# A change to a kernel

A Trainium2 kernel in raw Bass. Each change is traced through the code before it is run; then its result is given, and at the end why.

## The inputs

From the reference program:

~~~python
D_MODEL = 1024
BATCH = 1
SEQ = 512
DEPTH = 2
CHUNK = 64
N_MIXERS = 2
HEAD_DIM_GDN = 128
N_HEADS_GDN = D_MODEL // HEAD_DIM_GDN
GDN_DIM = N_HEADS_GDN * HEAD_DIM_GDN
CONV_K = 4
HEAD_DIM_FOX = 64
N_HEADS_FOX = D_MODEL // HEAD_DIM_FOX
FOX_DIM = N_HEADS_FOX * HEAD_DIM_FOX
Q_BLOCK = 128
N_GROUPS = 4
EXPERTS_PER_GROUP = 8
TOP_K = 2
D_EXPERT = D_MODEL // 4
EPS = 1e-6
kernel_name = 'hybrid_gdn_fox_hmoe_adaln'
_drawn_inputs = setup_inputs
def setup_inputs(seed: int = 0) -> dict:
    key = jax.random.key(seed)
    ks = jax.random.split(key, 24)
    nrm = lambda k, shape, s: jax.random.normal(k, shape, jnp.float32) * s
    n_a = (DEPTH + 1) // N_MIXERS
    n_b = DEPTH // N_MIXERS
    gdn_in = 4 * GDN_DIM + 2 * N_HEADS_GDN
    fox_in = 4 * FOX_DIM + N_HEADS_FOX
    dt = jnp.exp(jax.random.uniform(ks[7], (n_a, N_HEADS_GDN), jnp.float32,
                                    minval=math.log(1e-3), maxval=math.log(1e-1)))
    return {
        'x': nrm(ks[0], (BATCH, SEQ, D_MODEL), 1.0),
        'c': nrm(ks[1], (BATCH, D_MODEL), 1.0),
        'ada_w': nrm(ks[2], (DEPTH, D_MODEL, 6 * D_MODEL), 0.5 * D_MODEL ** -0.5),
        'ada_b': nrm(ks[3], (DEPTH, 6 * D_MODEL), 0.02),
        'gdn_w_in': nrm(ks[4], (n_a, D_MODEL, gdn_in), D_MODEL ** -0.5),
        'gdn_conv': nrm(ks[5], (n_a, CONV_K, 3 * GDN_DIM), CONV_K ** -0.5),
        'gdn_a_log': jnp.log(jax.random.uniform(ks[6], (n_a, N_HEADS_GDN), jnp.float32, minval=1.0, maxval=16.0)),
        'gdn_dt_bias': dt + jnp.log(-jnp.expm1(-dt)),
        'gdn_norm': 1.0 + nrm(ks[8], (n_a, HEAD_DIM_GDN), 0.02),
        'gdn_w_out': nrm(ks[9], (n_a, GDN_DIM, D_MODEL), GDN_DIM ** -0.5),
        'fox_w_in': nrm(ks[10], (n_b, D_MODEL, fox_in), D_MODEL ** -0.5),
        'fox_b_f': 3.0 + nrm(ks[11], (n_b, N_HEADS_FOX), 0.5),
        'fox_q_norm': 1.0 + nrm(ks[12], (n_b, HEAD_DIM_FOX), 0.02),
        'fox_k_norm': 1.0 + nrm(ks[13], (n_b, HEAD_DIM_FOX), 0.02),
        'fox_w_out': nrm(ks[14], (n_b, FOX_DIM, D_MODEL), FOX_DIM ** -0.5),
        'moe_w_group': nrm(ks[15], (DEPTH, D_MODEL, N_GROUPS), D_MODEL ** -0.5),
        'moe_b_group': nrm(ks[16], (DEPTH, N_GROUPS), 0.01),
        'moe_w_router': nrm(ks[17], (DEPTH, D_MODEL, N_GROUPS * EXPERTS_PER_GROUP), D_MODEL ** -0.5),
        'moe_b_router': nrm(ks[18], (DEPTH, N_GROUPS * EXPERTS_PER_GROUP), 0.01),
        'moe_w_gate_up': nrm(ks[19], (DEPTH, N_GROUPS, EXPERTS_PER_GROUP, D_MODEL, 2 * D_EXPERT), D_MODEL ** -0.5),
        'moe_w_down': nrm(ks[20], (DEPTH, N_GROUPS, EXPERTS_PER_GROUP, D_EXPERT, D_MODEL), D_EXPERT ** -0.5),
        'final_norm': 1.0 + nrm(ks[21], (D_MODEL,), 0.02),
    }
def setup_inputs(seed=0):
    import zlib
    import numpy as np
    out = dict(_drawn_inputs(seed))
    spreads = {}
    factors = {'gdn_norm': 6.449,
     'fox_b_f': 21.624,
     'fox_q_norm': 33.433,
     'fox_k_norm': 30.823,
     'moe_b_group': 30.096,
     'moe_b_router': 26.563,
     'final_norm': 7.515}
    for name, (base, spread) in spreads.items():
        noise = np.random.default_rng([zlib.crc32(name.encode()), seed]).standard_normal(out[name].shape)
        drawn = base * np.exp(spread * noise) if base else spread * noise
        out[name] = __import__('jax').numpy.asarray(drawn.astype(out[name].dtype))
    for name, factor in factors.items():
        out[name] = (out[name] * factor).astype(out[name].dtype)
    return out
~~~

## The kernel

This version passes the check below. Parts that the changes do not touch are left out, as marked.

~~~python
from contextlib import ExitStack
import numpy as np
import concourse.bass as bass
from concourse import mybir
F32 = mybir.dt.float32
F32R = mybir.dt.float32r
I32 = mybir.dt.int32
ALU = mybir.AluOpType
ACT = mybir.ActivationFunctionType
AX_X = mybir.AxisListType.X
P = 128
T, D = 512, 1024
NT, KD = T // P, D // P
H = 8
NG, EPG = 4, 8
NE = NG * EPG
DE = 256
CONV = 4
LEVELS = 7
EPS = 1e-6
ADA_W = 256
ADA_FIRST = 8
ADA_PER_HEAD = 8
ADA_HEADS = 5
PIECES = ((), (0, 1), (2,), (3,), (4, 5), (6,), (7,))
NEG = -1e30
WO = 3 * NT
MIX_W = 16 * H // 2 + 16
C = 64
# ... lines 30 to 32 left out
FIRST = 5
# ... lines 34 to 36 left out
def expert_plan():
    g = len(GROUPS)
    items, rank_at = [(p,) for p in range(FIRST)], list(range(FIRST))
    base, cap = [C * e for e in range(FIRST)] + [0] * (NE - FIRST), [C] * FIRST + [0] * (NE - FIRST)
    for n, b in enumerate(GROUPS):
        at = FIRST + 4 * n
        big, low, one = FIRST + b, FIRST + 2 * g - 1 + 2 * n, FIRST + g + n
        rank_at += [big, low, low + 1]
        base[big], cap[big] = C * len(items), C * BIG[b]
# ... lines 46 to 63 left out
class Link:
    def __init__(self, eng, sem, passed=None):
        self.eng, self.sem, self.base, self.k, self.passed = eng, sem, 0, 0, passed
    def __call__(self, ins):
        self.k += 1
        ins.then_inc(self.sem, 1)
        self.eng.wait_ge(self.sem, self.base + self.k)
# ... lines 71 to 74 left out
        self.base, self.k = i * per + self.start, 0
    def leave(self, n):
        assert self.k == self.per, f"links per iteration: {self.k}"
        self.base, self.k = self.start + n * self.per, 0
# ... lines 79 to 83 left out
def build(nc, x, rows, ada_w, ada_b, gdn_w, gdn_ab, gdn_a_log, gdn_dt_bias, gdn_w_out,
          fox_w, fox_f, fox_b_f, fox_w_out, moe_rout_w, moe_rout_b, moe_w_gate_up, moe_w_down, final_norm, out):
    ctx = ExitStack()
    with ctx:
        def sb(name, shape, dt=F32):
            return ctx.enter_context(nc.sbuf_tensor(name, shape, dt))
# ... lines 90 to 97 left out
        ada_rows = nc.dram_tensor("ada_rows", (12, 4, ADA_W), F32, kind="Internal").ap()
        ada_row = lambda i: ada_rows[i:i + 1].rearrange("a j c -> a (j c)")
        h_rows = [nc.dram_tensor(f"h_rows{i}", (T, D), F32, kind="Internal").ap() for i in range(2)]
        x_rows = nc.dram_tensor("x_rows", (T, D), F32, kind="Internal").ap()
        cum_rows = nc.dram_tensor("cum_rows", (2 * H, T), F32, kind="Internal").ap()
        y_rows = [nc.dram_tensor(f"y_rows{i}", (4 * T, D // 2), F32, kind="Internal").ap() for i in range(2)]
        x_at = sb_next()
        X = sb("X", [P, NT, D])
        hT_at = sb_next()
        hT = sb("hT", [P, KD, T])
        wr_at = sb_next()
        Wr = sb("Wr", [P, 4, KD, 512])
        hHi = sb_over(x_at, "hHi", [P, KD, T])
        hLo = sb_over(hT_at, "hLo", [P, KD, T])
# ... lines 112 to 114 left out
        shift_scale = sb("shift_scale", [P, 2, D])
        shiftB, scaleB = shift_scale[:, 0, :], shift_scale[:, 1, :]
        gateB = sb("gateB", [P, D])
        ident = sb("ident", [P, P])
        ones = sb("ones", [P, P])
        upto = sb("upto", [P, P])
        before = sb("before", [P, P])
        halves = sb("halves", [P, P])
        negmask = sb("negmask", [P, LEVELS, P])
# ... lines 124 to 129 stand in the diff
        bfb = sb("bfb", [P, 2 * H])
        routB = sb("routB", [P, 2, NG + NE])
        routW = sb("routW", [P, 2, KD, NG + NE])
        modq = sb("modq", [P, 2, 2, KD])
        abW = sb("abW", [P, KD, 2 * H])
        fW = sb("fW", [P, KD, 2 * H])
        taps = sb("taps", [P, 3 * CONV])
        iota_i = sb("iota_i", [P, NE], I32)
        iota_e = sb("iota_e", [P, NE])
# ... lines 139 to 144 stand in the diff
        ss = sb("ss", [P, NT])
        rstd = sb("rstd", [P, NT])
        eps_c = sb("eps_c", [P, 4])
        plan = sb("plan", [P, 3, NE])
# ... lines 149 to 152 left out
        class Carve:
            def __init__(self, at=0):
                self.at = at
            def __call__(self, *shape, dt=None):
                n = int(np.prod(shape))
                v = arena[:, self.at:self.at + n]
                self.at += n
                assert self.at <= AR, self.at
# ... lines 161 to 169 left out
        after_ot = cv.at
        cv = Carve(after_ot)
        hrow = [cv(D) for _ in range(2)]
        sq_junk = cv(D)
        ymul = cv(512)
        def first_item(a):
            rows_of = lambda slot: Wr[:, slot].rearrange("p k n -> p (k n)")
            return (rows_of(1), rows_of(3), arena, Dr[:].rearrange("p s n -> p (s n)"))[a // 2][:, (a % 2) * 2048:(a % 2) * 2048 + 2048]
# ... lines 178 to 187 left out
        XiT, Pp = cv(T), cv(T)
        nt = [None] + [cv(T) for _ in range(LEVELS - 1)]
        vnew = cv(2, P)
        S = cv(P)
# ... lines 192 to 256 left out
        sidx = cv(4, 1, dt=I32)
        gidx_i = cv(4, 1, dt=I32)
        hT_rows = hT[:].rearrange("p k t -> p (k t)")
# ... lines 260 to 264 left out
        Y = [arena[:, a:a + NT * D].rearrange("p (n d) -> p n d", n=NT) for a in (0, 8 * D)]
        PS = [ctx.enter_context(nc.psum_tensor(f"PS{i}", [P, 512], F32)) for i in range(8)]
        consts = sem("consts")
        small_in, small2_in = sem("small_in"), sem("small2_in")
        x_in = sem("x_in")
        cols_ps = sem("cols_ps")
        cols_ok = cols_ps
        modq_in = sem("modq_in")
        act_setup = sem("act_setup")
# ... lines 274 to 276 left out
        ada_first = sems("ada_first", ADA_FIRST // 2)
        ada_part, first_rows_ok = sem("ada_part"), sem("first_rows_ok")
        h_mod, ab_ps = sem("h_mod"), sem("ab_ps")
        ada_ps, ada_rowok = sem("ada_ps"), sem("ada_rowok")
        ada_out = sems("ada_out", 2)
        bc_in = sem("bc_in")
        gate_in = sem("gate_in")
        mix_w = sems("mix_w", 2)
# ... lines 285 to 291 stand in the diff
        x_out = sem("x_out")
        proj_ps = sem("proj_ps")
        ev_pj = sem("ev_pj")
        conv_ok = sem("conv_ok")
# ... lines 296 to 315 left out
        y_in = ada_first
        slots_ps = sem("slots_ps")
        fin_ok = sem("fin_ok")
        M = {n: sem(f"moe_{n}") for n in ("xt_ps", "xt", "gu_ps", "sg", "ac", "at_ps", "at", "dn_ps", "yo", "cp_g", "cp_s")}
# ... lines 320 to 329 left out
        over = lambda ap: ap.unsqueeze(2).to_broadcast([P, NT, P])
        @block.sync
        def _(sp):
            pairs = [0, 0]
            def load(dst, src, s, slow=False):
                sp.dma_start(dst, src, allow_slow_non_contiguous=slow).then_inc(s, 16)
            def ada_load(item, q, slot):
                load(Dr[:, slot, :], ada_w[item, q], ada_in[slot])
            def bias_load(item, s):
                load(ada_bias[0:97:32, item % 2, :], ada_b[item], s)
            def section_loads(w, h, slot, s):
                load(Wr[:, slot].rearrange("p k n -> p (k n)"), w[ds(h, 1)].rearrange("a p n -> p (a n)"), s)
# ... lines 342 to 352 stand in the diff
            load(dtb[:], gdn_dt_bias[0].partition_broadcast(P), small2_in)
            load(bfb[:], fox_b_f[0].partition_broadcast(P), small2_in)
            load(fW[:], fox_f, small2_in)
            load(routB[:], moe_rout_b.partition_broadcast(P), small2_in)
            load(routW[:], moe_rout_w, small2_in)
            sp.wait_ge(ada_ps, 2)
            section_loads(gdn_w, 1, 1, mix_w[1])
            def expert_load(i, e, slot):
                load(up_rows[slot], moe_w_gate_up[i, ds(e, 1)].rearrange("a p n -> p (a n)"), moe_w[slot])
            def down_load(i, e, slot):
                load(down_w[slot], moe_w_down[i, ds(e, 1)].rearrange("a p n -> p (a n)"), moe_d[slot])
            def ada_loads(d, parts):
# ... lines 365 to 378 stand in the diff
            def head_load(h, slot):
                sp.wait_ge(proj_ps, (h - 1) * 4)
                section_loads(gdn_w, h, slot, mix_w[slot])
            def out_load(w, nh, slot, s):
                load(Wr[:, slot].rearrange("p k n -> p (k n)"), w[nh], s)
            def after_projection(layer):
                sp.wait_ge((proj_ps, fpj_ps)[layer], 4 * H)
                out_load((gdn_w_out, fox_w_out)[layer], 1, 1, mix_w[1])
                if layer == 0:
                    load(X[:], x.rearrange("a (n p) d -> p (a n) d", p=P), x_in)
                else:
                    sp.wait_ge(x_out, 16 * NT)
                    load(X[:], x_rows.rearrange("(n p) d -> p n d", p=P), x_in)
# ... lines 392 to 397 left out
            for d in range(H - 2):
                head_load(d + 2, d % 2)
                if d < ADA_HEADS:
                    ada_loads(d, range(2, ADA_PER_HEAD))
                if d + 1 < ADA_HEADS:
# ... lines 403 to 405 left out
            def sublayer_rows(layer):
                for s in range(2):
                    if layer == 0:
                        sp.wait_ge(ada_out[s], 16 * ADA_HEADS)
# ... lines 410 to 423 left out
            def experts(i):
                m = M
                B = i * NI
                if i == 0:
                    sp.wait_ge(ada_part, ADA_PER_HEAD * ADA_HEADS)
# ... lines 429 to 512 left out
            def bias_rows(p):
                after(sp, cbt_ok, p * 2)
                load(cbS.rearrange("p a t -> p (a t)"),
                     cum_rows[ds(p * 2, 2), :].rearrange("a t -> (a t)").partition_broadcast(P), cb_in)
            sp.wait_ge(decay_dve, 7)
            load(cum_rows, cumn[0:2 * H, :], cum_out)
# ... lines 519 to 531 left out
            load(shiftB, final_norm.partition_broadcast(P), bc_in)
            combine_load(1)
            for n in range(NT):
                sp.wait_ge(fin_ok, n + 1)
                load(out[0, n * P:n * P + P, :], X[:, n, :], x_out)
            sp.wait_ge(x_out, 2 * 16 * NT)
        @block.tensor
        def _(pe):
            pairs = [0, 0]
            mm = nc.tensor.matmul
# ... lines 542 to 550 stand in the diff
                    hT_ready(phase, n - 2)
                for k in range(KD):
                    last = tr(PS[2 + 2 * (n % 2) + k // 4][:, (k % 4) * P:(k % 4) * P + P],
                              hrow[n % 2][:, k * P:k * P + P], ident[:])
                last.then_inc(n_tr, 1)
# ... lines 556 to 558 left out
            def narrow(phase, tiles, w, width):
                for n in tiles:
                    hT_ready(phase, n)
                    if phase % 2 and n == 0:
                        pe.wait_ge(r_pos, 4 * (phase // 2) + 1)
                    for k in range(KD):
                        last = mm(PS[6][:, n * width:(n + 1) * width], tile(hT[:, k, :], n), w[:, k, :],
# ... lines 566 to 572 stand in the diff
                    for j in range(4):
                        last = mm(bank[32 * j:32 * j + 32, 0:ADA_W], cact[:, 2 * q + kk:2 * q + kk + 1].to_broadcast([P, 32]),
# ... lines 575 to 600 stand in the diff
                return mm(out_ap, a_lo, b_hi, start=False, stop=(k == KD - 1))
            def project(s, slot, a, b):
                for f in range(a, b):
                    m, k = f // KD, f % KD
                    if m == 0:
                        if isinstance(s, int) and s < 2:
                            pe.wait_ge(w_lo_pool, KD * s + k + 1)
                        else:
                            pe.wait_ge(w_lo, (s - 2) * KD + (k + 1))
                    if m == 0 and isinstance(s, int) and s == 0:
                        pe.wait_ge(h_lo, k + 1)
                    if k == 0:
                        n = s * 4 + (m - 1)
                        after(pe, ev_pj, n)
                    last = mm3(PS[m % 2][:], Whi[:, slot * KD + k, m * P:m * P + P], Wlo[:, slot * KD + k, m * P:m * P + P],
# ... lines 616 to 622 stand in the diff
            def ada_parts(d, parts):
                for r in parts:
                    slot = r % 2
                    if r == 4:
                        after(pe, ot_ok, d)
                    pe.wait_ge(ada_in[slot], (d * 6 + (2, 3, 5, 6)[r // 2]) * 16 if slot == 0 else (d * 4 + (r // 2 + 1)) * 16)
                    quarters((PS[2], PS[7])[r // 4], Dr[:, slot, :], r % 4).then_inc(ada_part, 1)
            def ada_stored(d):
                if isinstance(d, int):
                    return 2 * min(d, ADA_HEADS)
                return d * 2
            def front(d):
                pe.wait_ge(row_ok, d + 1)
                after(pe, ada_rowok, ada_stored(d))
                for n in range(NT):
                    last = mm(tile(PS[2], n), lah[:, n:n + 1].to_broadcast([P, P]), upto[:], start=True, stop=True)
                last.then_inc(gb_ps, 1)
                pe.wait_ge(sq_ok, d * 2 + 1)
                for n in range(NT):
                    last = tr(tile(PS[3], n), tile(qkv[1], n), ident[:])
                last.then_inc(k_ps, 1)
                for n in range(NT):
                    last = mm(PS[4 + n // 2][:, (n % 2) * 256:(n % 2) * 256 + 256].rearrange("p (m t) -> p m t", m=2),
# ... lines 646 to 648 left out
            def delta(d, fill, par, more=True):
                with_ada = not isinstance(d, int) or d < ADA_HEADS
# ... lines 651 to 689 left out
                pe.wait_ge(lv_ok, (d + 1) * (2 * LEVELS - 3))
# ... lines 691 to 720 left out
                mm(PS[6][:], ones[:], osq, start=True, stop=True).then_inc(sso_ps, 1)
# ... lines 722 to 748 left out
            def out_projection(layer, w_sem, ready, ready_n):
# ... lines 750 to 755 left out
                base = layer * WO
                for nh in range(2):
                    pe.wait_ge(w_sem[nh], (layer + 1) * MIX_W)
                    for n in range(NT):
                        u = nh * NT + n
                        if u >= 2:
                            pe.wait_ge(wo_ok, base + u - 1)
# ... lines 763 to 780 left out
            def experts(i):
# ... lines 782 to 799 left out
                def gate_up_parts(out_bank, rows_t, w):
                    for k in range(KD):
                        at = rows_t[:, k % 4, C * (k // 4):C * (k // 4) + C]
# ... lines 803 to 811 left out
                def gate_up_two(out_bank, rows_t, ws):
                    for k in range(KD):
                        for g in range(2):
                            for b in range(2):
                                at = C * (k // 4) + 32 * b
# ... lines 817 to 819 left out
                def down_two(out_bank, act_t, ws):
                    for k in range(2):
                        for g in range(2):
                            for b in range(2):
                                at = C * k + 32 * b
# ... lines 825 to 843 left out
                def turn_act(e):
                    pe.wait_ge(m["ac"], B + e + 1)
                    tr(tile(PS[4], 0), ac[e % 2], ident[:]).then_inc(m["at_ps"], 1)
                def down(e):
                    u = e % 2
                    pe.wait_ge(m["at"], B + e + 1)
# ... lines 850 to 879 left out
                with pe.If(n_p > 0):
                    with pe.Fori(0, n_p) as j:
# ... lines 882 to 889 left out
                        for u in range(2):
                            pe.wait_ge(more_dve, jj * 6 + (u + 3))
                            tr(tile(PS[4], 0), ac[u], ident[:]).then_inc(more_pe, 1)
# ... lines 893 to 915 left out
            def project_pair(p, slot, a, b):
                for f in range(a, b):
# ... lines 918 to 920 left out
                    if m == 0 and isinstance(p, int) and p == 0:
                        pe.wait_ge(h_lo, KD + k + 1)
# ... lines 923 to 928 left out
            def attend(p, fill):
                pe.wait_ge(fev, p * 4 + 2)
                mm(PS[7][:], halves[:], sqr[0], start=True, stop=True).then_inc(fs_ps, 1)
                mm(PS[5][:], halves[:], sqr[1], start=True, stop=True).then_inc(fs_ps, 1)
# ... lines 933 to 974 left out
            for k in range(KD + 2):
                if k < KD:
                    mm(PS[6][:, (NT - 1) * 2 * H:NT * 2 * H], tile(hT[:, k, :], NT - 1), fW[:, k, :],
                       start=(k == 0), stop=(k == KD - 1)).then_inc(ab_ps, 1)
# ... lines 979 to 994 left out
        def _(act):
# ... lines 996 to 1010 left out
            def h_parts(phase):
                act.wait_ge(n_h, 4 * phase + NT)
                if phase:
                    act.wait_ge(x_out, 16 * NT)
                act.wait_ge(n_tb, 4 * phase + NT)
                act.wait_ge(n_ta, 4 * phase + NT)
                for k in range(KD):
                    cp(hHi[:, k, :], hT[:, k, :]).then_inc(h_hi, 1)
            def rstd_tile(phase, n):
                link(A(sq_junk, X[:, n, :], ACT.Square, accum_out=ss[:, n:n + 1]))
                rsqrt(rstd[:, n:n + 1], ss[:, n:n + 1], 1.0 / D, 0.0, ss[:, n:n + 1]).then_inc(n_rs, 1)
# ... lines 1022 to 1034 left out
            def take_tile(phase, n):
                act.wait_ge(n_tr, 4 * phase + n + 1)
                if phase == 2:
                    for k in range(4):
                        ins = A(hT[:, k, n * P:n * P + P], PS[2 + 2 * (n % 2)][:, k * P:k * P + P], ACT.Identity,
                                bias=modc[:, 0, k:k + 1], scale=modc[:, 1, k:k + 1])
                    ins.then_inc(n_ta, 1)
                    return
# ... lines 1043 to 1049 stand in the diff
            act.wait_ge(x_in, 16)
            for n in range(NT):
                rstd_tile(0, n)
                if n > 0:
                    take_tile(0, n - 1)
# ... lines 1055 to 1058 left out
            for k in range(KD):
                act.wait_ge(h_mod, k + 1)
                cp(hHi[:, k, :], hT[:, k, :]).then_inc(h_hi, 1)
            act.wait_ge(small2_in, 16 * 6)
            link(A(nega[:], nega[:], ACT.Exp))
            nc.scalar.mul(nega[:], nega[:], -1.0).then_inc(act_setup, 1)
# ... lines 1065 to 1079 left out
            def delta(d, s, take, par, w_n=None):
# ... lines 1081 to 1097 left out
                for l in range(1, LEVELS):
                    act.wait_ge(p_ps, d * 6 + l)
                    cp(Pp, PS[4][:]).then_inc(p_ok, 1)
# ... lines 1101 to 1137 left out
            def ada_item(d, i):
                if not isinstance(d, int) or d < ADA_HEADS:
                    act.wait_ge(ada_rowok, d * 2 + (i + 1))
                    act.dma_start(ada_rows[ds(d * 2 + (2 + i), 1)].rearrange("a j c -> (a j) c"), ada_acc[0:97:32, i, :]).then_inc(ada_out[i], 16)
# ... lines 1142 to 1161 left out
            def experts(i):
# ... lines 1163 to 1173 left out
                def act_turned(e, u):
# ... lines 1175 to 1177 left out
                    cp(acT[u], PS[4][:, 0:P]).then_inc(m["at"], 1)
# ... lines 1179 to 1284 left out
        def _(dve):
            pairs = [0, 0]
            TT, TS, STT = nc.vector.tensor_tensor, nc.vector.tensor_scalar, nc.vector.scalar_tensor_tensor
            link = Link(dve, dve_link)
# ... lines 1289 to 1306 stand in the diff
            def h_tile(phase, n):
                dve.wait_ge(n_rs, 4 * phase + n + 1)
                if n >= 2:
                    if phase % 2:
# ... lines 1311 to 1315 left out
            def take_tile(phase, n):
                dve.wait_ge(n_tr, 4 * phase + n + 1)
                if phase == 2:
                    for k in range(4):
                        ins = TS(hT[:, 4 + k, n * P:n * P + P], PS[3 + 2 * (n % 2)][:, k * P:k * P + P],
                                 modc[:, 1, 4 + k:5 + k], modc[:, 0, 4 + k:5 + k], ALU.mult, ALU.add)
                    ins.then_inc(n_tb, 1)
                    return
                cpv(hT[:, 4:8, n * P:n * P + P], PS[3 + 2 * (n % 2)][:].rearrange("p (k j) -> p k j", k=4)).then_inc(n_tb, 1)
            for n in range(NT):
                dve.wait_ge(n_rs, n + 1)
                if n >= 2:
                    dve.wait_ge(n_tr, n - 1)
                TS(hrow[n % 2], X[:, n, :], rstd[:, n:n + 1], None, ALU.mult).then_inc(n_h, 1)
# ... lines 1330 to 1353 stand in the diff
            link(TT(hn(t_ab), ab[:, :, 0:H], dtb[:].unsqueeze(1).to_broadcast([P, NT, H]), ALU.add))
            link(TS(t_ab2, t_ab, -1.0, None, ALU.mult))
            TT(t_ab2, t_ab2, t_ab, ALU.min)
            cpv(hn(beta), ab[:, :, H:2 * H]).then_inc(decay_dve, 1)
            dve.wait_ge(decay_act, 1)
            link(STT(out=la, in0=t_ab, scalar=0.0, in1=t_ab2, op0=ALU.max, op1=ALU.add))
            dve.wait_ge(act_setup, 2)
            link(TT(hn(la), hn(la), nega[:].unsqueeze(1).to_broadcast([P, NT, H]), ALU.mult))
            link(TS(beta, beta, 1.0, None, ALU.add))
            nc.vector.reciprocal(beta, beta).then_inc(decay_dve, 1)
            dve.wait_ge(decay_ps, 1)
            link(cpv(gc, PS[5][:, 0:32]))
            link(cpv(egl, PS[5][:, 32:64]))
            TT(kdecay, egl, gc, ALU.subtract).then_inc(decay_dve, 1)
            dve.wait_ge(decay_act, 2)
            TS(nbeg, nbeg, -1.0, None, ALU.mult).then_inc(decay_dve, 1)
# ... lines 1370 to 1372 left out
            def conv(s, m, taps_now=range(CONV)):
                src = cin[m % 2]
                for j in taps_now:
                    tap = taps[:, j * 3 + m:j * 3 + m + 1]
                    if j == 0:
                        dve.wait_ge(row_ok, s + 1)
                        dve.wait_ge(ev_pj, s * 4 + (m + 1))
                        link(TS(qkv[m], src[:, 0:T], tap, None, ALU.mult))
# ... lines 1381 to 1393 left out
            def ada_item(d, i):
                dve.wait_ge(ada_part, d * ADA_PER_HEAD + 4 * (i + 1))
                after(dve, ada_out[i], d * 16)
                TT(ada_acc[:, i, :], (PS[2], PS[7])[i][:, 0:ADA_W], ada_bias[:, i, :], ALU.add).then_inc(ada_rowok, 1)
# ... lines 1398 to 1401 left out
            def delta(d, s, par, split=True):
# ... lines 1403 to 1415 left out
                TT(t4(XiT), t4(XiT), ident[:].unsqueeze(1).to_broadcast([P, NT, P]), ALU.add).then_inc(xt_ok, 1)
# ... lines 1417 to 1426 left out
                for l in range(1, LEVELS):
# ... lines 1428 to 1431 left out
                    dve.wait_ge(lv_ps, lv if l < LEVELS - 1 else lv - 1)
                    TT(XiT, XiT, PS[6][:], ALU.add).then_inc(lv_ok, 1)
# ... lines 1434 to 1438 left out
                    for k in PIECES[l] if split else ():
                        dve.wait_ge(w_hi, d * KD + (2 * KD + k + 1))
                        at = ds((d % 2) * KD + k, 1)
                        TT(Wlo[:, at, :], Wr[:, 0:2].rearrange("p s k n -> p (s k) n")[:, at, :], Whi[:, at, :],
                           ALU.subtract).then_inc(w_lo, 1)
# ... lines 1444 to 1447 left out
                for n in range(NT - 1):
                    dve.wait_ge(s_ps, d * 3 + (n + 1))
                    if n == 0:
                        cpv(S, PS[6][:, 0:P]).then_inc(s_ok, 1)
# ... lines 1452 to 1503 left out
            def route(i):
# ... lines 1505 to 1531 left out
                TT(e21, m2, m1, ALU.subtract).then_inc(r_both, 1)
# ... lines 1533 to 1560 left out
            def by_rows(i):
                if i == 0:
                    dve.wait_ge(consts, 5)
# ... lines 1564 to 1570 left out
            def order():
# ... lines 1572 to 1577 left out
                cpv(order_i, order_f).then_inc(idx_ok, 1)
# ... lines 1579 to 1640 left out
            def slot_table(part, c0, c1):
                cs = slice(c0, c1)
                made = PS[5][:, 256 + c0:256 + c1]
# ... lines 1644 to 1649 left out
            def experts(i):
                m = M
                B = i * NI
                def rows(e, u):
# ... lines 1654 to 1656 left out
                    cpv(xgT[u].rearrange("p k j -> p (k j)"), PS[2 + u][:]).then_inc(m["xt"], 1)
# ... lines 1658 to 1711 left out
                with dve.If(n_p > 0):
                    with dve.Fori(0, n_p) as j:
                        jj = so_far(pairs, i, j)
                        for u in range(2):
                            dve.wait_ge(more_pe, jj * 8 + (9 + u))
                            cpv(xgT[u].rearrange("p k j -> p (k j)"), PS[2 + u][:]).then_inc(more_dve, 1)
# ... lines 1718 to 1758 left out
            STT(out=lf, in0=tf1, scalar=0.0, in1=tf2, op0=ALU.min, op1=ALU.subtract).then_inc(decay_dve, 1)
            dve.wait_ge(decay_ps, 2)
            TS(cumn[0:2 * H, :], PS[5][0:2 * H, :], -1.0, None, ALU.mult).then_inc(decay_dve, 1)
            def attend(p):
                dve.wait_ge(fr_ok, p * 2 + 1)
                STT(out=qh, in0=qkr[0], scalar=cols[:, 105:106], in1=sqr[0], op0=ALU.mult, op1=ALU.mult).then_inc(qkh_ok, 1)
                dve.wait_ge(fr_ok, p * 2 + 2)
                STT(out=kh, in0=qkr[1], scalar=cols[:, 106:107], in1=sqr[1], op0=ALU.mult, op1=ALU.mult).then_inc(qkh_ok, 1)
                for qt in range(NT):
                    w = (qt + 1) * P
                    for a in range(2):
# ... lines 1770 to 1778 left out
                        TS(nmx[:, u:u + 1], mx[:, u:u + 1], -1.0, None, ALU.mult).then_inc(sc_ok, 1)
                    for a in range(2):
# ... lines 1781 to 1783 left out
                        TS(pS[a][:, 0:w], pS[a][:, 0:w], rinv[:, u:u + 1], None, ALU.mult).then_inc(pn_ok, 1)
# ... lines 1785 to 1800 left out
        def _(pool):
# ... lines 1802 to 1806 left out
            g.memset(ada_bias[:], 0.0).then_inc(consts, 1)
            g.memset(ones[:], 1.0)
            link(g.memset(ident[:], 0.0))
            sel = g.affine_select
            sel(out=ident[:], in_=ident[:], pattern=[[-1, P]], compare_op=ALU.not_equal, fill=1.0, base=0, channel_multiplier=1)
            sel(out=upto[:], in_=ones[:], pattern=[[1, P]], compare_op=ALU.is_ge, fill=0.0, base=0, channel_multiplier=-1).then_inc(consts, 1)
            sel(out=before[:], in_=ones[:], pattern=[[1, P]], compare_op=ALU.is_ge, fill=0.0, base=-1, channel_multiplier=-1)
            link(g.memset(halves[:], 0.0))
            g.memset(halves[0:64, 0:64], 1.0)
            g.memset(halves[64:P, 64:P], 1.0).then_inc(consts, 1)
            pool.wait_ge(consts, 3)
            g.memset(eps_c[:, 0:1], EPS)
# ... lines 1819 to 1826 stand in the diff
            g.memset(half_m1[0:C], -1.0)
            link(g.iota(iota_i[:], pattern=[[1, NE]], base=0, channel_multiplier=0))
            g.tensor_copy(iota_e[:], iota_i[:])
            g.tensor_copy(iota_r[:], hT[:, 3, P:2 * P].bitcast(I32))
            g.tensor_copy(dest1[:].rearrange("p k n -> p (k n)"), hT[:, 3, 0:2 * NT].bitcast(I32)).then_inc(consts, 1)
            pool.wait_ge(consts, 4)
            def weights_lo(slot, n, pieces=range(KD)):
                for k in pieces:
                    pool.wait_ge(w_hi, n + (k + 1))
                    at = ds(slot * KD + k, 1)
                    if not isinstance(slot, int):
                        passed()
                    g.tensor_tensor(Wlo[:, at, :], Wr[:, 0:2].rearrange("p s k n -> p (s k) n")[:, at, :], Whi[:, at, :],
                                    ALU.subtract).then_inc(w_lo_pool, 1)
# ... lines 1841 to 1844 left out
            def head_rows(s):
# ... lines 1846 to 1849 left out
                g.tensor_copy(taps[:].unsqueeze(2), cols[:, 0:3 * CONV * KD].rearrange("p (c h) -> p c h", h=KD)[:, :, ds(s, 1)])
                g.tensor_copy(lah, la[:, ds(s * NT, NT)]).then_inc(row_ok, 1)
            def delta(d, s, par):
# ... lines 1853 to 1856 left out
                for l in range(1, LEVELS):
                    g.tensor_tensor(t4(nt[l]), t4(aT), negmask[:, l:l + 1, :].to_broadcast([P, NT, P]), ALU.mult).then_inc(nt_ok, 1)
            pool.wait_ge(cols_ok, 2)
# ... lines 1860 to 1970 left out
            ins.then_inc(consts, 1)
            experts(0)
            weights_lo(0, H * KD)
            def attend(p, split=True):
# ... lines 1975 to 1977 left out
                for a in range(2):
                    for qt in range(NT):
                        w = (qt + 1) * P
                        last = g.affine_select(out=cbT[a][:, offs[qt]:offs[qt] + w], in_=cbS[:, a, 0:w], pattern=[[-1, w]],
                                               compare_op=ALU.is_ge, fill=NEG, base=qt * P, channel_multiplier=1)
# ... lines 1983 to 1992 left out
def laid_out(a):
    by_k = lambda w, lead: w.reshape(lead + (KD, P, w.shape[-1]))
    g = {}
    g["x"] = a["x"]
    rows = np.zeros((P, P), np.float32)
# ... lines 1998 to 2007 stand in the diff
    def out_halves(w):
        return w[0].reshape(KD, P, 2, 512).transpose(2, 1, 0, 3).reshape(2, P, KD * 512)
    def rest(w):
        return w[0, :, 4 * D:].reshape(KD, P, 2 * H).transpose(1, 0, 2)
# ... lines 2012 to 2018 left out
    g["moe_rout_w"] = w.reshape(2, KD, P, NG + NE).transpose(2, 0, 1, 3)
    g["moe_rout_b"] = np.concatenate([a["moe_b_group"], a["moe_b_router"]], axis=1)
    w = a["moe_w_gate_up"].reshape(2, NE, KD, P, 2, 2, P)
    g["moe_w_gate_up"] = w.transpose(0, 1, 3, 2, 5, 4, 6).reshape(2, NE, P, KD * 512)
    g["moe_w_down"] = a["moe_w_down"].reshape(2, NE, 2, P, D).transpose(0, 1, 3, 2, 4).reshape(2, NE, P, 2 * D)
# ... lines 2024 to 2040 left out
~~~

## The check

Each version is built for the chip and then run in the instruction-level simulator with its race detector on. The run must end, and the outputs must be finite and agree with the reference within bounds. A version can fail by a data race, a semaphore race, a deadlock, NaN or inf, wrong values, a read of memory that it has not written, or a refusal by the build. The simulator fills memory that was never written with NaN and refuses most reads of bytes that still belong to an earlier tile.

## Change 1, to the kernel above

~~~diff
--- before.py
+++ after.py
@@ -124,6 +124,7 @@
         negtri = sb("negtri", [P, P])
         rows_in = sb("rows_in", [P, P])
         cols = sb("cols", [P, P])
+        first_bias = cols[:, 107:107 + 2 * KD].rearrange("p (i k) -> p i k", i=2)
         cact = sb("cact", [P, KD])
         nega = sb("nega", [P, H])
         dtb = sb("dtb", [P, H])
@@ -139,6 +140,7 @@
         iota_r = sb("iota_r", [P, P])
         dest1 = sb("dest1", [P, 2, NT])
         half_m1 = sb("half_m1", [P, 1])
+        group_heads = sb("group_heads", [P, 1])
         ada_acc = sb("ada_acc", [P, 2, ADA_W])
         ada_bias = sb("ada_bias", [P, 2, ADA_W])
         modc = sb("modc", [P, 2, KD])
@@ -285,7 +287,7 @@
         moe_w = sems("moe_w", 4) + [ada_in[0]]
         moe_w_from = (0, 0, 0, 0, 16 * 6 * ADA_HEADS)
         moe_d = sems("moe_d", 2) + [small_in, small2_in, ada_in[1]]
-        moe_d_from = (0, 0, 16 * 4, 16 * 6, 16 * 4 * ADA_HEADS)
+        moe_d_from = (0, 0, 16 * 2, 16 * 6, 16 * 4 * ADA_HEADS)
         n_rs, n_h, n_tr, n_ta, n_tb = sem("n_rs"), sem("n_h"), sem("n_tr"), sem("n_ta"), sem("n_tb")
         h_hi, h_lo = sem("h_hi"), sem("h_lo")
         w_hi, w_lo, w_lo_pool = sem("w_hi"), sem("w_lo"), sem("w_lo_pool")
@@ -342,11 +344,8 @@
             load(rows_in[:], rows, small_in)
             load(X[:], x.rearrange("a (n p) d -> p (a n) d", p=P), x_in)
             load(abW[:], gdn_ab, small_in)
-            sp.wait_ge(consts, 1)
-            for item in range(2):
-                bias_load(item, small_in)
             for a in range(ADA_FIRST):
-                load(first_item(a), ada_w[a // 4, a % 4], ada_first[a // 2])
+                load(first_item(a), ada_w[a % 2, a // 2], ada_first[a // 2])
                 if a == 3:
                     section_loads(gdn_w, 0, 0, mix_w[0])
             load(nega[:], gdn_a_log[0].partition_broadcast(P), small2_in)
@@ -365,14 +364,12 @@
                 for r in parts:
                     a = d * ADA_PER_HEAD + r
                     if a < 2:
-                        sp.wait_ge(ada_ps, ADA_FIRST)
+                        sp.wait_ge(ada_ps, 3 * 3 + 2)
                     else:
                         sp.wait_ge(ada_part, a - 1)
                     item = 2 + a // 4
                     if r % 4 == 0:
-                        if item < 4:
-                            sp.wait_ge(first_rows_ok, 2)
-                        else:
+                        if item >= 4:
                             sp.wait_ge(ada_rowok, item - 3)
                         bias_load(item, ada_in[0])
                     ada_load(item, r % 4, r % 2)
@@ -542,9 +539,9 @@
             tr = nc.tensor.transpose
             def tile(ap, n):
                 return ap[:, n * P:n * P + P]
-            def busy(products):
+            def busy(products, bank=7):
                 for _ in range(products):
-                    mm(PS[7][:], ident[:], negmask[:, 0:4, :].rearrange("p l j -> p (l j)"), start=True, stop=True)
+                    mm(PS[bank][:], ident[:], ones[:].unsqueeze(1).to_broadcast([P, 4, P]), start=True, stop=True)
             def norm_transposes(phase, n):
                 pe.wait_ge(n_h, 4 * phase + n + 1)
                 if n >= 2:
@@ -566,7 +563,7 @@
                                   start=(k == 0), stop=(k == KD - 1))
                 return last
             pe.wait_ge(consts, 3)
-            pe.wait_ge(small_in, 16 * 4)
+            pe.wait_ge(small_in, 16 * 2)
             tr(PS[0][:, 0:P], rows_in[:], ident[:]).then_inc(cols_ps, 1)
             def quarters(bank, w, q):
                 for kk in range(2):
@@ -575,26 +572,42 @@
                                   w[:, kk * 4 * ADA_W + j * ADA_W:kk * 4 * ADA_W + j * ADA_W + ADA_W],
                                   start=(q == 0 and kk == 0), stop=(q == 3 and kk == 1))
                 return last
-            pe.wait_ge(act_setup, 1)
-            for a in range(ADA_FIRST):
-                if a % 2 == 0:
-                    pe.wait_ge(ada_first[a // 2], 32)
-                quarters((PS[7], PS[0])[a // 4], first_item(a), a % 4).then_inc(ada_ps, 1)
-                if a in (1, 3):
-                    norm_transposes(0, a - 1)
-                    norm_transposes(0, a)
-            pe.wait_ge(first_rows_ok, 2)
-            for i in range(2):
-                for kk in range(2):
-                    at = (2 * i + kk) * 4
-                    last = mm(PS[1][:, at:at + 4], ada_acc[:, i, kk * P:kk * P + P], ident[:, 0:P:32], start=True, stop=True)
-            last.then_inc(ada_ps, 1)
-            for k in range(KD):
+            def first_quarter(c):
+                pe.wait_ge(ada_first[c], 32)
+                for item in range(2):
+                    for r in range(2):
+                        for j in range(4):
+                            k = 4 * r + j
+                            last = mm((PS[7], PS[0])[item][32 * j:32 * j + 32, ADA_W * (c % 2):ADA_W * (c % 2) + ADA_W],
+                                      cact[:, k:k + 1].to_broadcast([P, 32]), first_item(2 * c + item)[:, k * ADA_W:k * ADA_W + ADA_W],
+                                      start=(r == 0), stop=(r == 1))
+                    last.then_inc(ada_ps, 1)
+            def first_columns(c):
+                pe.wait_ge(first_rows_ok, c + 1)
+                for item in range(2):
+                    for kk in range(2):
+                        at = item * KD + 2 * c + kk
+                        last = mm(PS[1][:, at:at + 1], ada_acc[:, item, kk * P:kk * P + P], group_heads[:], start=True, stop=True)
+                last.then_inc(ada_ps, 1)
+            def write_and_decay(k):
                 pe.wait_ge(h_mod, k + 1)
                 for n in range(NT):
                     last = mm(PS[6][:, n * 2 * H:(n + 1) * 2 * H], tile(hT[:, k, :], n), abW[:, k, :],
                               start=(k == 0 and n == 0), stop=(k == KD - 1 and n == NT - 1))
                 last.then_inc(ab_ps, 1)
+            busy(2, 5)
+            pe.wait_ge(act_setup, 1)
+            pe.wait_ge(cols_ok, 3)
+            for c in range(4):
+                first_quarter(c)
+                if c == 0:
+                    for n in range(NT):
+                        norm_transposes(0, n)
+                first_columns(c)
+                if c > 0:
+                    write_and_decay(2 * c - 2)
+                    write_and_decay(2 * c - 1)
+                busy((0, 4, 1, 0)[c], 5)
             def mm3(out_ap, a_hi, a_lo, b_hi, b_lo, k):
                 mm(out_ap, a_hi, b_hi, start=(k == 0), stop=False)
                 mm(out_ap, a_hi, b_lo, start=False, stop=False)
@@ -616,7 +629,10 @@
                                hHi[:, k, :], hLo[:, k, :], k)
                     if k == KD - 1:
                         last.then_inc(proj_ps, 1)
-            project(0, 0, 0, KD)
+            project(0, 0, 0, 2)
+            write_and_decay(6)
+            write_and_decay(7)
+            project(0, 0, 2, KD)
             pe.wait_ge(decay_dve, 2)
             mm(PS[5][:, 0:32], upto[:], la, start=True, stop=True)
             mm(PS[5][:, 32:64], ones[:], la, start=True, stop=True).then_inc(decay_ps, 1)
@@ -1043,7 +1059,7 @@
                 cp(hT[:, 0:4, n * P:n * P + P], PS[2 + 2 * (n % 2)][:].rearrange("p (k j) -> p k j", k=4)).then_inc(n_ta, 1)
             nc.scalar.preload_act_table(ACT.Silu)
             act.wait_ge(consts, 4)
-            act.wait_ge(small_in, 16 * 4)
+            act.wait_ge(small_in, 16 * 2)
             act.wait_ge(cols_ok, 2)
             A(cact[:], cols[:, 96:104], ACT.Silu).then_inc(act_setup, 1)
             log_exp_tables()
@@ -1289,18 +1305,21 @@
             cpv = nc.vector.tensor_copy
             dve.wait_ge(cols_ps, 1)
             cpv(cols[:], PS[0][:, 0:P]).then_inc(cols_ok, 1)
-            dve.wait_ge(consts, 4)
-            xi = hT[:, 0, 0:P].bitcast(I32)
-            xj = hT[:, 0, P:2 * P].bitcast(I32)
-            xl = hT[:, 1, 0:P].bitcast(I32)
-            xf = hT[:, 2, 0:P]
-            link(TT(xi, xi, xj, ALU.bitwise_xor))
-            TS(negtri[:], upto[:], -1.0, -NEG, ALU.add, ALU.mult)
-            for l in range(LEVELS):
-                link(TS(xl, xi, l, None, ALU.logical_shift_right))
-                link(TS(xf, xl, 1.0, -1.0, ALU.is_equal, ALU.mult))
-                link(TT(negmask[:, l, :], xf, before[:], ALU.mult))
+            dve.wait_ge(consts, 3)
+            nc.vector.tensor_reduce(group_heads[:], ident[:, 0:P:32], AX_X, ALU.add)
             dve.wait_ge(cols_ok, 2)
+            TS(first_bias[:, 1, :], first_bias[:, 1, :], 1.0, None, ALU.add).then_inc(cols_ok, 1)
+            xi, xj, xl = Pp[:, 0:P].bitcast(I32), Pp[:, P:2 * P].bitcast(I32), XiT[:, 0:P].bitcast(I32)
+            xf = XiT[:, P:2 * P]
+            def triangle_masks(levels):
+                if 0 in levels:
+                    dve.wait_ge(consts, 4)
+                    link(TT(xi, xi, xj, ALU.bitwise_xor))
+                    TS(negtri[:], upto[:], -1.0, -NEG, ALU.add, ALU.mult)
+                for l in levels:
+                    link(TS(xl, xi, l, None, ALU.logical_shift_right))
+                    link(TS(xf, xl, 1.0, -1.0, ALU.is_equal, ALU.mult))
+                    link(TT(negmask[:, l, :], xf, before[:], ALU.mult))
             def scale_one(phase):
                 dve.wait_ge(bc_in, 32 * ((phase + 1) // 2))
                 link(TS(scaleB, scaleB, 1.0, None, ALU.add))
@@ -1330,24 +1349,32 @@
                 if n > 0:
                     take_tile(0, n - 1)
             take_tile(0, NT - 1)
-            for i in range(2):
-                dve.wait_ge(ada_ps, 4 * (i + 1))
-                TT(ada_acc[:, i, :], (PS[7], PS[0])[i][:, 0:ADA_W], ada_bias[:, i, :], ALU.add).then_inc(first_rows_ok, 1)
-            dve.wait_ge(ada_ps, ADA_FIRST + 1)
-            of_k = lambda ap: ap.rearrange("p (j kk) -> p kk j", kk=2)
-            made = PS[1][:, 0:2 * KD].rearrange("p (i kk j) -> p i kk j", i=2, kk=2)
-            cpv(of_k(modc[:, 0, :]), made[:, 0])
-            link(TS(of_k(modc[:, 1, :]), made[:, 1], 1.0, None, ALU.add))
+            def h_part(phase, k):
+                dve.wait_ge(h_hi, phase // 2 * KD + k + 1)
+                if phase == 0:
+                    dve.wait_ge(ab_ps, k + 1)
+                TT(hLo[:, k, :], hT[:, k, :], hHi[:, k, :], ALU.subtract).then_inc(h_lo, 1)
+            made = PS[1][:, 0:2 * KD].rearrange("p (i k) -> p i k", i=2)
             dve.wait_ge(n_ta, NT)
-            for k in range(KD):
-                TS(hT[:, k, :], hT[:, k, :], modc[:, 1, k:k + 1], modc[:, 0, k:k + 1], ALU.mult, ALU.add).then_inc(h_mod, 1)
+            for c in range(4):
+                dve.wait_ge(ada_ps, 3 * c + 2)
+                cpv(ada_acc[:, 0, :], PS[7][:, ADA_W * (c % 2):ADA_W * (c % 2) + ADA_W])
+                cpv(ada_acc[:, 1, :], PS[0][:, ADA_W * (c % 2):ADA_W * (c % 2) + ADA_W]).then_inc(first_rows_ok, 1)
+                dve.wait_ge(ada_ps, 3 * c + 3)
+                of_c = slice(2 * c, 2 * c + 2)
+                link(TT(modc[:, :, of_c], made[:, :, of_c], first_bias[:, :, of_c], ALU.add))
+                for k in (2 * c, 2 * c + 1):
+                    TS(hT[:, k, :], hT[:, k, :], modc[:, 1, k:k + 1], modc[:, 0, k:k + 1], ALU.mult, ALU.add).then_inc(h_mod, 1)
+                if c > 0:
+                    h_part(0, 2 * c - 2)
+                    h_part(0, 2 * c - 1)
+                triangle_masks((range(0, 2), range(2, 6), range(6, 7), ())[c])
+            h_part(0, 6)
+            h_part(0, 7)
             def h_parts(phase):
                 for k in range(KD):
-                    dve.wait_ge(h_hi, phase // 2 * KD + k + 1)
-                    dve.wait_ge(ab_ps, phase // 2 * KD + k + 1)
-                    TT(hLo[:, k, :], hT[:, k, :], hHi[:, k, :], ALU.subtract).then_inc(h_lo, 1)
+                    h_part(phase, k)
             hn = lambda ap: ap.rearrange("p (h n) -> p n h", h=H)
-            h_parts(0)
             dve.wait_ge(ab_ps, KD)
             dve.wait_ge(small2_in, 16 * 6)
             ab = PS[6][:, 0:NT * 2 * H].rearrange("p (n c) -> p n c", n=NT)
@@ -1819,8 +1846,8 @@
             g.memset(eps_c[:, 1:2], 1.0)
             g.memset(eps_c[:, 2:3], EPS * EPS * P)
             g.memset(eps_c[:, 3:4], float(np.log(64 ** -0.5)))
-            g.iota(hT[:, 0, 0:P].bitcast(I32), pattern=[[1, P]], base=0, channel_multiplier=0)
-            g.iota(hT[:, 0, P:2 * P].bitcast(I32), pattern=[[0, P]], base=0, channel_multiplier=1)
+            g.iota(Pp[:, 0:P].bitcast(I32), pattern=[[1, P]], base=0, channel_multiplier=0)
+            g.iota(Pp[:, P:2 * P].bitcast(I32), pattern=[[0, P]], base=0, channel_multiplier=1)
             g.iota(hT[:, 3, 0:2 * NT].bitcast(I32), pattern=[[2 * T, 2], [2 * P, NT]], base=1, channel_multiplier=2)
             g.iota(hT[:, 3, P:2 * P].bitcast(I32), pattern=[[0, 2], [1, C]], base=0, channel_multiplier=0)
             link(g.memset(half_m1[:], 0.0))
@@ -1998,10 +2025,12 @@
     rows[0:CONV * 24] = a["gdn_conv"].reshape(CONV * 24, P)
     rows[96:104] = a["c"].reshape(KD, P)
     rows[104] = a["gdn_norm"][0]
+    rows[107:107 + 2 * KD] = a["ada_b"].reshape(12, KD, P)[0:2].reshape(2 * KD, P)
     rows[105, 0:64], rows[105, 64:] = a["fox_q_norm"][0], a["fox_q_norm"][0]
     rows[106, 0:64], rows[106, 64:] = a["fox_k_norm"][0], a["fox_k_norm"][0]
     g["rows"] = rows
     g["ada_w"] = a["ada_w"].reshape(2, 4, 2, P, 6, D).transpose(0, 4, 1, 3, 2, 5).reshape(12, 4, P, 2 * D)
+    g["ada_w"][0:2] = a["ada_w"][0].reshape(KD, P, 6, 4, ADA_W).transpose(2, 3, 1, 0, 4)[0:2].reshape(2, 4, P, 2 * D)
     g["ada_b"] = a["ada_b"].reshape(12, 4, ADA_W)
     def sections(w):
         return w[0, :, 0:4 * D].reshape(KD, P, 4, H, P).transpose(3, 1, 0, 2, 4).reshape(H, P, KD * 512)
~~~

### Trace

**Step 1. Hunks in order.**
- `first_bias` is a view of `cols[:, 107:123]`. `group_heads` is a new [P, 1] SBUF tensor.
- `moe_d_from` for `small_in` drops from 64 to 32.
- sync: two bias loads and `wait_ge(consts, 1)` go, and `first_item` loads become `ada_w[a % 2, a // 2]`.
- `ada_loads`: the `ada_ps` threshold becomes 11, and the `first_rows_ok` wait goes.
- PE: `busy` takes a bank and reads `ones`. The `small_in` wait becomes 32.
- PE: the eight-quarter loop becomes `first_quarter`, `first_columns` and `write_and_decay`, on PS[7], PS[0], PS[1], PS[6] and PS[5].
- PE: `project(0, 0, 0, KD)` is split around `write_and_decay(6)` and `(7)`.
- ACT: the `small_in` wait becomes 32.
- DVE: builds `group_heads`, adds 1 to the scale bias, and moves mask scratch to `Pp`/`XiT`.
- DVE: a four-trip modulation loop, a new `h_part`, and a rewritten `h_parts`.
- Pool: the iotas move from `hT` to `Pp`.
- Host: bias rows 107 to 122, and a new layout for `ada_w[0:2]`.

**Step 2. Do the `small_in` and `cols_ok` counts agree?** `rows_in` and `abW` give 32, matching both waits and `moe_d_from`. `cols_ps` and `cols_ok` are one semaphore: the PE transpose makes 1, the DVE copy 2, the bias `TS` 3. DVE waits 1 then 2, ACT waits 2 and PE waits 3. ACT reads columns 96 to 103 while the `TS` writes 115 to 122, so those bytes are disjoint.

**Step 3. Are the weights and bias in the right order?** The host array is (item, c, P, k, 256), and 8·256 = 2048 = 2D. Load `a` = 2c + item fetches `ada_w[item, c]` into `first_item(2c + item)`, on `ada_first[c]`, twice 16 = 32. The matmul uses `cact[:, k]` with columns `k*256`, k = 4r + j, so quadrant j sums k = j and 4 + j. `group_heads` holds 1 at partitions 0, 32, 64 and 96, so `first_columns` sums the four quadrants. Column `item*KD + 2c + kk` agrees with `made` and with bias row 107 + 8i + k. Values agree.

**Step 4. `ada_ps` by hand.** Trip 0 makes 1, 2, 3; trip 1 makes 4, 5, 6; trip 3 makes 10, 11, 12. DVE waits 3c + 2 and 3c + 3: 2 and 3, 5 and 6, 11 and 12. sync's `wait_ge(ada_ps, 2)` frees Wr slot 1, which only c = 0 reads. The 11 frees `Dr`, which only c = 3 reads. The dropped `consts` wait for `ada_bias` is covered: PE passes `consts` 3 before any `ada_ps` increment. The dropped `first_rows_ok` guarded a DVE read of `ada_bias` that no longer exists there.

**Step 5. PSUM banks.** Can PE write PS[7] while DVE copies from it? `first_columns(c)` waits `first_rows_ok` c + 1 before `first_quarter(c + 1)`, so no. PS[1] for c + 1 waits `first_rows_ok` c + 2, which DVE raises after its linked `modc` add of trip c. `busy(…, 5)` after c = 1 follows `first_rows_ok` 2, later on DVE than `take_tile(0, 3)`, the reader of PS[5]; ACT reads PS[4] there. Column halves of PS[7] and PS[0] form groups one after another, and a `start` clears bits rather than data, as the Trainium skill's PSUM page says, so finished columns survive.

**Step 6. Deadlock in the four trips?** c = 0: PE posts 2, DVE copies, PE posts 3, DVE modulates k = 0, 1 and makes levels 0, 1. c = 1: PE posts 5 unaided, DVE copies, PE posts 6 and runs `write_and_decay(0)`, for which `h_mod` 1 is already there. DVE `h_part(0, 0)` waits `ab_ps` 1 and `h_hi` 1; both come. Last: DVE `h_part(0, 6)` waits `ab_ps` 7. PE reaches it after `project(0, 0, 0, 2)`, which needs `h_lo` 1 and 2 only, posted in trip 1. No cycle in the printed lines.

**Step 7. `Pp` and `XiT` as scratch.** Iotas go into `Pp` before `consts` 4, and `triangle_masks` waits 4. Whether these carve ranges meet `hrow`, `sq_junk` or arena columns 0 to 4095 rests on lines left out (161 to 169 and 178 to 187). No finding can rest on it.

**Step 8. New operands.** `busy` passes a [P, 4, P] broadcast as moving operand to a [P, 512] output: 512 elements each, one bank. Whether the builder demands equal ranks is not shown. `group_heads` reads `ident` after `consts` 3, and is covered for PE by the later `cols_ok` 3 of the same FIFO engine.

**Step 9. `h_parts`: what went with the removed wait?** Before, every phase ran `dve.wait_ge(ab_ps, phase // 2 * KD + k + 1)`. Now `h_part` has:
`if phase == 0: dve.wait_ge(ab_ps, k + 1)`.
So a phase 2 call keeps only `dve.wait_ge(h_hi, phase // 2 * KD + k + 1)`. It then writes `hLo[:, k, :]`, and `hLo = sb_over(hT_at, "hLo", [P, KD, T])` is the very bytes of `hT[:, k, :]`.

Who reads those bytes in phase 2? PE: `mm(PS[6][:, (NT - 1) * 2 * H:NT * 2 * H], tile(hT[:, k, :], NT - 1), fW[:, k, :], …).then_inc(ab_ps, 1)`, for k = 0 to 7, making `ab_ps` 9 to 16. Those counts are exactly what the removed wait took.

Does `h_hi` imply the PE read? ACT `h_parts(2)` waits `n_h` 12, `x_out`, `n_tb` 12 and `n_ta` 12, then copies and increments `h_hi`. The same tile-ready counts are what lets PE begin its last-tile products. No PE increment after those products is among them.

By trips: k = 0, ACT posts `h_hi` 9 and DVE may overwrite `hT[:, 0]` while PE has yet to read columns 384 to 511 of it. k = 4 with `h_hi` 13 and k = 7 with `h_hi` 16 are alike. PE's own `h_lo` wait in `project_pair` orders DVE before a later PE read of `hLo`, not the earlier PE read of `hT` before the DVE write.

**Step 10. Could something else close it?** The phase 2 call itself lies in lines left out, and an `ab_ps` wait ahead of it is not shown. ACT's definition is printed whole and has none. The architecture page says engines are parallel and ordered only by semaphores. The write-after-read pair stands open.

**Step 11. Weighing.** The first-phase rewrite traces clean apart from the unseen carve ranges and the operand rank of `busy`. The strongest finding is the in-place split of `hT` in the second mixer, no longer ordered after the forget-gate products. The forecast is a data race between PE's read of `hT[:, k]` and DVE's write of `hLo[:, k]`.

Verdict before the run: it fails with a data race (chance of passing: 17 in 100).

### Result

The version failed with a data race.

~~~text
RaceCondition: Single-core race (core 0)
WRITE(hLo_50) without proper synchronization with prior op READ(hT) which is PE instruction #3390, but this WRITE is only synchronized with PE instructions through #3389.
Prior Instruction I-6332 :  PE Matmult wait:S[n_tb]>=12 out=[dt.float32@PS6_set+48:[[512, 128], [1, 16]]] in=[dt.float32@fW_set:[[128, 128], [1, 16]], dt.float32@hT_set+384:[[4096, 128], [1, 128]]] start_tensor_calc=True stop_tensor_calc=False tile_size=(128, 128) tile_position=(0, 0)  update:S[ab_ps]++1
Current Instruction I-12256 : DVE TensorTensor wait:S[h_hi]>=9 out=[dt.float32r@hLo_50_set:[[4096, 128], [1, 512]]] in=[dt.float32@hT_set:[[4096, 128], [1, 512]], dt.float32r@hHi_49_set:[[4096, 128], [1, 512]]] op=AluOpType.subtract  update:S[h_lo]++1
~~~

## Trying a fix

Step 9 found this fault: DVE I-12256, released by `h_hi` 9, writes `hLo_50` over the `hT` bytes that PE I-6332 (#3390) reads. That product posts `ab_ps` 9, the count `h_part` now skips; DVE knows PE only through #3389.

~~~diff
--- before.py
+++ after.py
@@ -1352,6 +1352,5 @@
             def h_part(phase, k):
                 dve.wait_ge(h_hi, phase // 2 * KD + k + 1)
-                if phase == 0:
-                    dve.wait_ge(ab_ps, k + 1)
+                dve.wait_ge(ab_ps, phase // 2 * KD + k + 1)
                 TT(hLo[:, k, :], hT[:, k, :], hHi[:, k, :], ALU.subtract).then_inc(h_lo, 1)
             made = PS[1][:, 0:2 * KD].rearrange("p (i k) -> p i k", i=2)
~~~

Phase 0 keeps its thresholds 1 to 8, so the interleaved start is unchanged. Phase 2 waits 9 to 16, one per last-tile forget-gate product, before each overwrite of `hT[:, k]`. PE posts those counts in the loop that the earlier version already paired with these waits, so a new deadlock is unlikely. The remaining risk is a later fault, or wrong values from the new bias and weight layouts, which the race stopped short of showing. Chance of passing: 90 in 100.

The patched version passed the check.

The pass confirms that this wait closes the reported race and that no further fault shows in the check; the patched version was not run on a chip. It cures the fault with the order the pair needs: each second-layer overwrite follows the product that reads the same `hT[:, k, :]`. It gives up only the second phase's relaxed wait. The change's other hunks passed together, so no single one is proven alone.

## Why change 1 failed

A write has to be ordered after every earlier read of the same bytes by another engine. The rule comes from the message; the Trainium skill's architecture page agrees that engines run in parallel, ordered only by semaphores, and calls unsynchronised access to the same memory a real hazard. Before the change, the unconditional `ab_ps` wait protected these lines in both phases. The result on a chip could thus be wrong too (not run).

The trace in hindsight. The forecast before the run of the change was right, and step 9 decided it. On recount step 4 holds: Wr slot 1 is `rows_of(1)`, used for a // 2 = 0, so only c = 0 reads it, and `Dr` serves a = 6 and 7, which is c = 3.

Step 1 says that the iotas move from `hT` to `Pp`; in that hunk only two do, and the two into `hT[:, 3]` stay. Step 7 rested on left-out carve lines, and step 8 left the rank question of `busy` open. The patched version keeps the `Pp`/`XiT` scratch and the `busy` operand and passes, which settles both for the check. Step 10 could not see the phase 2 call; the message shows that no wait there closed the pair.

To carry over. When a wait becomes conditional, list for every case that no longer runs it which access that wait ordered before a later write to the same bytes, and find the wait that still orders the pair.
